# A change to a kernel

A Trainium2 kernel in Tile. Each change is traced through the code before it is run; then its result is given, and at the end why.

## The inputs

From the reference program:

~~~python
D_MODEL = 1024
BATCH = 1
SEQ = 1024
DEPTH = 2
GRID_W = 64
CTX_LEN = 256
MIX_WIDTH = D_MODEL
F_GROUPS = 4
F_CH = MIX_WIDTH // 2 // F_GROUPS
F_WIDTH = F_GROUPS * F_CH
H_DIFF = 4
DH = MIX_WIDTH // 2 // H_DIFF // 2
DV = 2 * DH
QK_WIDTH = H_DIFF * 2 * DH
ATT_WIDTH = H_DIFF * DV
F0 = 0
Q0 = F0 + F_WIDTH
K0 = Q0 + QK_WIDTH
V0 = K0 + QK_WIDTH
G0 = V0 + ATT_WIDTH
EVEN_IN = G0 + MIX_WIDTH
CONV_WIDTH = MIX_WIDTH
CONV_K = 3
ODD_IN = 4 * CONV_WIDTH
N_EVEN = (DEPTH + 1) // 2
N_ODD = DEPTH // 2
ROPE_BASE = 10000.0
Q_BLOCK = 128
EPS = 1e-6
ATTN_SCALE = DH ** -0.5
kernel_name = "hybrid_fourier_diffattn_shortconv_dit"
_drawn_inputs = setup_inputs
def setup_inputs(seed: int = 0) -> dict:
    key = jax.random.key(seed)
    ks = jax.random.split(key, 20)
    f32 = jnp.float32
    D = D_MODEL
    nrm = lambda k, shape, s: (jax.random.normal(k, shape, f32) * s)
    return {
        "x": nrm(ks[0], (BATCH, SEQ, D), 1.0),
        "c": nrm(ks[1], (BATCH, D), 1.0),
        "ctx": nrm(ks[2], (BATCH, CTX_LEN, D), 1.0),
        "c_ctx": nrm(ks[3], (D,), 1.0),
        "norm_g": 1.0 + nrm(ks[4], (DEPTH, D), 0.02),
        "ada_w": nrm(ks[5], (DEPTH, D, 3 * D), D ** -0.5),
        "ada_b": nrm(ks[6], (DEPTH, 3 * D), 0.01),
        "even_w_in": nrm(ks[7], (N_EVEN, D, EVEN_IN), D ** -0.5),
        "even_q_norm": 1.0 + nrm(ks[8], (N_EVEN, DH), 0.02),
        "even_k_norm": 1.0 + nrm(ks[9], (N_EVEN, DH), 0.02),
        "even_lambda_q1": nrm(ks[10], (N_EVEN, DH), 0.1),
        "even_lambda_k1": nrm(ks[11], (N_EVEN, DH), 0.1),
        "even_lambda_q2": nrm(ks[12], (N_EVEN, DH), 0.1),
        "even_lambda_k2": nrm(ks[13], (N_EVEN, DH), 0.1),
        "even_subln": 1.0 + nrm(ks[14], (N_EVEN, DV), 0.02),
        "even_w_out": nrm(ks[15], (N_EVEN, MIX_WIDTH, D), MIX_WIDTH ** -0.5),
        "odd_w_in": nrm(ks[16], (N_ODD, D, ODD_IN), D ** -0.5),
        "odd_conv_w": nrm(ks[17], (N_ODD, CONV_K, CONV_WIDTH), CONV_K ** -0.5),
        "odd_w_out": nrm(ks[18], (N_ODD, CONV_WIDTH, D), CONV_WIDTH ** -0.5),
    }
def setup_inputs(seed=0):
    import zlib
    import numpy as np
    out = dict(_drawn_inputs(seed))
    spreads = {}
    factors = {'even_q_norm': 8.0,
     'even_k_norm': 8.0,
     'even_lambda_q1': 8.0,
     'even_lambda_q2': 3.592,
     'even_subln': 7.583}
    for name, (base, spread) in spreads.items():
        noise = np.random.default_rng([zlib.crc32(name.encode()), seed]).standard_normal(out[name].shape)
        drawn = base * np.exp(spread * noise) if base else spread * noise
        out[name] = __import__('jax').numpy.asarray(drawn.astype(out[name].dtype))
    for name, factor in factors.items():
        out[name] = (out[name] * factor).astype(out[name].dtype)
    return out
~~~

## The kernel

This version passes the check below. Parts that the changes do not touch are left out, as marked.

~~~python
from contextlib import ExitStack
import numpy as np
import concourse.bass as bass
import concourse.tile as tile
from concourse import mybir
F32 = mybir.dt.float32
F32R = mybir.dt.float32r
AF = mybir.ActivationFunctionType
ALU = mybir.AluOpType
AX = mybir.AxisListType
PSUM = bass.MemoryType.PSUM
ENG = mybir.EngineType
MANUAL = {ENG.PE, ENG.DVE, ENG.Activation, ENG.Pool}
P = 128
D = 1024
DV = 128
T = 1024
TC = 256
KT = 8
NTC = TC // P
NK = NTC + T // P
NKEY = NK * P
# ... lines 23 to 25 left out
NB = 512
POOLK = 256
S_C, S_G, S_B, S_CW, S_SUB, S_QG, S_KG, S_L = 0, 16, 32, 80, 104, 105, 169, 233
S_N = 489
def block_kernel(tc, A):
# ... lines 31 to 40 left out
    def cls(*names):
        for n in names:
            pools.pop(n)[0].__exit__(None, None, None)
    f32 = lambda t: t.bitcast(F32)
    hsl = [slice(0, NB), slice(NB, T)]
    halves = lambda t: [t[:, h] for h in hsl]
    def part(src, o, eng):
        nc.scalar.copy(out=o[:, 0, :], in_=src)
# ... lines 49 to 85 left out
    def ada_load(L, j):
        ts = []
        for q in range(2):
            t = adap.tile([P, 4, NB], F32, name="ada_raw", bufs=3)
            nc.sync.dma_start(out=t, in_=A["ada"][L, j, q])
            ts.append(t)
# ... lines 92 to 100 left out
    def ada_ev(ps, n=NB):
        ev = post.tile([P, NB], F32, name="ada_ev", tag="o", bufs=4)
        nc.scalar.copy(out=ev[:, :n], in_=ps[:, :n])
# ... lines 104 to 110 left out
    def ada_use(L, j, p3, ks=None):
        n = p3.shape[2]
        bb = S_B + 24 * L
        if j < 4:
            ks = ks or slice(2 * j, 2 * j + 2)
            nk = ks.stop - ks.start
            nc.vector.tensor_tensor(
                out=shiftc[L][:, ks, :n], in0=p3[:, 0:nk, :],
                in1=small[:, bb + ks.start:bb + ks.stop].unsqueeze(2).broadcast_to([P, nk, n]), op=ALU.add)
# ... lines 120 to 126 left out
        else:
            ks = slice(4 * (j - 4), 4 * (j - 4) + 4)
            nc.vector.tensor_tensor(
                out=gate[L][:, ks], in0=p3[:, :, 0],
                in1=small[:, bb + 16 + 4 * (j - 4):bb + 16 + 4 * (j - 4) + 4], op=ALU.add)
    wpools = [[wp, 6]]
    wq, W, wsrc = [], [], []
    def wraw():
        if wsrc:
            raw = wp.tile([P, P * KT], F32, name="wraw", bufs=2)
            nc.sync.dma_start(out=raw, in_=wsrc.pop(0))
            wq.append(raw)
    def whalf(raw, w, c, eng):
        nc.scalar.copy(out=w[0][:, c], in_=raw[:, c])
        eng.tensor_tensor(out=w[1][:, c], in0=raw[:, c], in1=f32(w[0][:, c]), op=ALU.subtract)
    def wtiles():
        pool, nhi = wpools[0]
        wpools.append(wpools.pop(0))
        W.append(tuple(pool.tile([P, P * KT], F32R, name=q, bufs=nhi) for q in ("whi", "wlo")))
        return W[-1]
    def wnext(n=1, eng=nc.vector):
        for _ in range(n):
            if not wq:
                return
            whalf(wq.pop(0), wtiles(), slice(0, P * KT), eng)
            wraw()
# ... lines 153 to 166 left out
        ps = pst.tile([P, 8], F32, name="ps_ss", tag="t", bufs=2)
# ... lines 168 to 187 left out
    def rms_rows(dg, n, pool, tag):
        psr = ps_rows(dg, n)
        r = pool.tile([P, NB], F32, name="r", tag=tag[0], bufs=tag[1])
        nc.scalar.copy(out=r[:, :n], in_=psr[:, :n])
        return r
    def modulated(xs, n, L, ks, col, pool, tag, bufs, eng):
        hs = []
        for k in ks:
# ... lines 196 to 199 left out
            nc.scalar.copy(out=hi, in_=x)
            hs.append((hi, pool.tile([P, n], F32R, name="hlo", tag=tag, bufs=bufs)))
# ... lines 202 to 222 left out
    kd = tc.dram_tile((2, NH, P, NK, P), F32, name="kd")
    qd = tc.dram_tile((2, NH, P, KT, P), F32, name="qd")
    vd = tc.dram_tile((NH, P, NK, P), F32, name="vd")
    def proj_step(ps, tt, c, k):
        if tt < NTC:
            hh, hl = (a[:, tt * P:(tt + 1) * P] for a in HC[k])
        else:
            half, o = divmod(tt - NTC, 4)
            hh, hl = (a[:, o * P:(o + 1) * P] for a in H[half][k])
        whi, wlo = (w[:, (k % 2) * NB:(k % 2 + 1) * NB] for w in W[4 * c + k // 2])
        nc.tensor.matmul(ps, lhsT=hh, rhs=whi, start=k == 0, stop=False)
        nc.tensor.matmul(ps, lhsT=hl, rhs=whi, start=False, stop=False)
        nc.tensor.matmul(ps, lhsT=hh, rhs=wlo, start=False, stop=k == KT - 1)
    jobs, cols = [], []
    def tick(q=None):
        q = jobs if q is None else q
        if q:
            q.pop(0)()
    def proj_tok(tt, c, at=()):
        ps = acc.tile([P, NB], F32, name="ps_tok", tag="acc", bufs=6)
        for k in range(KT):
            if k in at:
                tick()
            if k == 7:
                tick(cols)
            proj_step(ps, tt, c, k)
        return ps
# ... lines 250 to 262 left out
    def qk_a(ps, w, tt, kn=None):
        kn = kn or qk_scaled(ps, qk_norm(ps))
        k3 = kn.rearrange("p (a d) -> p a d", d=64)
        ctx_ = w == 1 and tt < NTC
        if not ctx_:
            t = tt - NTC
# ... lines 269 to 283 left out
        return od, w, tt
    def qk_b(*a):
        jobs.append(lambda: qk_t(*a))
    def qk_t(od, w, tt):
# ... lines 288 to 291 left out
        nc.scalar.copy(out=th, in_=pt)
        tl = post.tile([P, NB], F32R, name="tl", tag="tl", bufs=2)
        nc.vector.tensor_sub(out=tl, in0=pt, in1=f32(th))
        for i, t in enumerate((th, tl)):
            dst = (qd, kd)[w][i, :, :, tt - NTC * (1 - w), :]
# ... lines 297 to 305 left out
    for k in range(2):
        araw.append(adap.tile([P, KT, 2 * P], F32, name="ada_raw", bufs=3))
# ... lines 308 to 311 left out
    for k in range(KT):
        t = hcp.tile([P, TC], F32, name="xc", tag="hc", bufs=17)
        nc.sync.dma_start(out=t, in_=A["ctxT"][k])
        xc.append(t)
    first = [2, 3, 4, 5, 0, 1]
    accs = [acc.tile([P, NB], F32, name="ps_tok", tag="acc", bufs=6) for _ in first]
    fins = []
# ... lines 319 to 372 left out
    ps = token_sums([a0], NB)
# ... lines 374 to 377 left out
    raw, w = wq.pop(0), wtiles()
# ... lines 379 to 398 left out
    def ada_next():
        psa = ada_ps()
        a = araw.pop(0)
# ... lines 402 to 404 left out
    def w_split():
        raw, w = wq.pop(0), wtiles()
# ... lines 407 to 414 left out
    araw.append(ada_load(0, 3))
# ... lines 416 to 420 left out
    x_next(1)
    ctx_next(1)
    steps(0, 4, 5)
    steps(1, 0, 1)
    ev = ada_next()
    w_split()
    steps(1, 2)
    load_x(1)
    nc.sync.dma_start(out=rope, in_=A["rope"])
    wraw()
    wraw()
    ada_col(0, 2, ev)
    x_next(2)
    sq1, a1 = squares_sum(xs[1], NB, post)
    for k in range(KT):
        sq1(k)
    ctx_next(2)
    steps(1, 3, 4, 5)
    steps(2, 0, 1)
    ev = ada_next()
    steps(2, 2)
    ps1 = token_sums([a1], NB)
    d1 = diag(ps1, NB)
    w_split()
    ada_col(0, 3, ev)
    x_next(3)
    steps(2, 3)
    rows[1] = rms_rows(d1, NB, post, ("tl", 2))
    rope_gains(1)
    x_scale(1, 0, 1, 2, 3)
    x_hi(1, 0, 1, 2, 3)
    x_lo(1, 0, 1)
    steps(2, 4, 5)
    steps(3, 0, 1)
    s8 = qk_norm(accs[0])
    ctx_next(3)
    kn = [qk_scaled(accs[0], s8)]
    x_scale(1, 4, 5)
    x_hi(1, 4, 5)
    x_lo(1, 2, 3)
    s8 = qk_norm(accs[1])
    x_scale(1, 6, 7)
    x_hi(1, 6, 7)
    x_lo(1, 4, 5)
    kn.append(qk_scaled(accs[1], s8))
    x_lo(1, 6, 7)
    qa = [qk_a(accs[0], 1, first[0], kn.pop(0))]
    steps(3, 2, 3, 4, 5)
    wnext()
    rope_gains(0)
    wnext()
    man.__exit__(None, None, None)
    man = tc.manual_schedule(engines={ENG.PE})
    man.__enter__()
    adas = [(0, 4), (0, 5)] + [(1, j) for j in range(6)]
    evs, sums = [], []
    alds = []
    def ada_m(half, np_=0):
        if half == 0 and adas:
            evs.append((*adas.pop(0), post.tile([P, NB], F32, name="ada_sum", tag="o", bufs=4), alds.pop()))
            if adas:
                alds.append(ada_load(*adas[0]))
        if not evs:
            return
        s, ts = evs[-1][2:]
        for i in range(4):
            k = i + 4 * half
            if i >= 4 - np_:
                nc.scalar.activation(out=ts[half][:, i, :], in_=ts[half][:, i, :], func=AF.Copy, scale=cs[:, k, 0:1])
                G.tensor_tensor(out=s, in0=s, in1=ts[half][:, i, :], op=ALU.add)
            elif k:
                V.scalar_tensor_tensor(out=s, in0=ts[half][:, i, :], scalar=cs[:, k, 0:1], in1=s, op0=ALU.mult,
                                       op1=ALU.add)
            else:
                V.tensor_scalar(out=s, in0=ts[0][:, 0, :], scalar1=cs[:, 0, 0:1], scalar2=None, op0=ALU.mult)
        if half:
            sums.append(evs.pop()[:3])
    def ada_c(L, j, s):
        ps2 = pst.tile([P, 4], F32, name="ps_col", tag="t", bufs=2)
        for b in range(4):
            nc.tensor.matmul(ps2[:, b:b + 1], lhsT=s[:, b * P:(b + 1) * P], rhs=ones[:, 0:1], start=True, stop=True)
        ada_use(L, j, ps2.unsqueeze(2))
    def ada_step(n):
        if n % 2 and sums:
            cols.append(lambda a=sums.pop(): ada_c(*a))
    for i, tt in enumerate(first):
        qk_b(*(qa.pop(0) if qa else qk_a(accs[i], 1, tt, kn.pop(0) if kn else None)))
    for tt in range(len(first), NK):
        qk_b(*qk_a(proj_tok(tt, 0, (6,) if tt > len(first) + 1 else ()), 1, tt))
    wnext(2)
    for tt in range(NK):
        if tt == 1:
            wnext(2)
        ada_step(tt)
        if tt == 0:
            alds.append(ada_load(*adas[0]))
        ps = proj_tok(tt, 1, (4,))
        ada_m(tt % 2)
        v = post.tile([P, NB], F32, name="vo", tag="o", bufs=4)
        nc.scalar.copy(out=v, in_=ps)
        nc.sync.dma_start(out=vd[:, :, tt, :].rearrange("h p d -> p h d"),
# ... lines 522 to 536 stand in the diff
        tt = lambda out, x, y, op: nc.gpsimd.tensor_tensor(out=out, in0=x, in1=y, op=op)
        if p == 5:
            src = s1()
            tt(src, b[:, lo], b[:, hi], ALU.add)
            tt(b[:, lo], b[:, lo], a[:, lo], ALU.subtract)
            tt(a[:, lo], src, a[:, lo], ALU.subtract)
            if (g, 2) in done:
                tt(a[:, hi], a[:, hi], a[:, lo], ALU.subtract)
        else:
            src = {1: a[:, lo], 2: a[:, hi], 6: a[:, lo], 7: b[:, lo], 4: b[:, hi], 3: a[:, hi]}[p]
        w = out(src, eng or (nc.gpsimd if p in (4, 7) else nc.vector))
        if p == 2 and (g, 5) in done:
            tt(a[:, hi], a[:, hi], a[:, lo], ALU.subtract)
        done.add((g, p))
        return w
    def quarters(ps, w, x, start, mid=None):
        for k in range(4):
            if mid and k == mid[0]:
                mid[1]()
            a, b = (w[:, i, k * P:(k + 1) * P] for i in range(2))
# ... lines 557 to 568 stand in the diff
    arena = [at0.tile([P, 8 * NB], F32R, name=f"arena{i}") for i in range(2)]
    v0 = at0.tile([P, NKEY], F32, name="v0", bufs=1)
    EO = [[arena[i // 2][:, (2 * (i % 2) + q) * T:(2 * (i % 2) + q + 1) * T].rearrange("p (n c) -> p n c", n=2)
           for q in range(2)] for i in range(4)]
    ge = opn("ge", "right")
    ftab = opn("ftab", "right")
    NQ2 = NB // 2
    tabs = ftab.tile([P, 4, 2, 2, NQ2], F32R, name="tabs")
    nc.gpsimd.dma_start(out=tabs, in_=A["dft"])
    ftx = ftab.tile([P, NQ2 + 2], F32R, name="ftx")
    nc.gpsimd.dma_start(out=ftx, in_=A["dftx"])
    zrow, alt = ftx[:, 0:NQ2], ftx[:, NQ2:NQ2 + 2]
    cht = ftab.tile([P, 4, P], F32R, name="cht")
    nc.gpsimd.dma_start(out=cht, in_=A["dftc"])
    fx = opn("fx", "right")
    for n in range(2):
        eo = []
        for m in (n, n + 2):
            psa = pf.pop(0) if pf else proj_tok(NTC + m, 3)
            a = fx.tile([P, NB], F32, name="fa", bufs=1)
            nc.scalar.copy(out=a, in_=psa)
            psb = pf.pop(0) if pf else proj_tok(NTC + m + 4, 3)
            for i, op in enumerate((ALU.add, ALU.subtract)):
                e = fx.tile([P, NB], F32, name=f"fe{i}", bufs=2)
                nc.vector.tensor_tensor(out=e, in0=a, in1=psb, op=op)
                eo.append(e)
        ea, oa, eb, ob = eo
        us = [v0[:, 0:NB], ea, v0[:, NB:T], oa]
        add = lambda o, a, b, op=ALU.add: nc.vector.tensor_tensor(out=o, in0=a, in1=b, op=op)
        row = lambda o, a: nc.vector.tensor_copy(out=o[0:1, :], in_=a[0:1, :])
        add(us[0], ea, eb)
        add(ea, ea, eb, ALU.subtract)
        add(us[2], oa, ob, ALU.subtract)
        if n == 0:
            row(us[2], ea)
            row(ea, oa)
        add(oa, oa, ob)
        if n == 0:
            row(oa, ob)
        for (h, l), u in zip(EO, us):
            nc.scalar.copy(out=h[:, n, :], in_=u)
            nc.vector.tensor_sub(out=l[:, n, :], in0=u, in1=f32(h[:, n, :]))
    cls("fx")
    fev = opn("fev", "right")
    fod = tc.dram_tile((4, P, T), F32, name="fod")
    def split(pool, src, n, name, bufs=1):
        hi = pool.tile([P, n], F32R, name=name + "h", bufs=bufs)
        nc.scalar.copy(out=hi, in_=src)
        lo = pool.tile([P, n], F32R, name=name + "l", bufs=bufs)
        nc.vector.tensor_sub(out=lo, in0=src, in1=f32(hi))
        return hi, lo
    def fft_a(g):
        cs_ = slice(g * P, (g + 1) * P)
        pc = acc.tile([P, NB], F32, name="ps_gc", tag="acc", bufs=6)
        ps = acc.tile([P, NB], F32, name="ps_gs", tag="acc", bufs=6)
        p5 = pst.tile([P, 8], F32, name="ps_g5", tag="t", bufs=2)
        for i in range(4):
            pp = (pc, ps)[i // 2][:, (i % 2) * NQ2:(i % 2 + 1) * NQ2]
            for n in range(2):
                xh, xl = (x[:, n, cs_] for x in EO[i])
                th, tl = tabs[:, i, 0, n], tabs[:, i, 1, n]
                nc.tensor.matmul(pp, lhsT=xh, rhs=th, start=n == 0, stop=False)
                nc.tensor.matmul(pp, lhsT=xh, rhs=tl, start=False, stop=False)
                nc.tensor.matmul(pp, lhsT=xl, rhs=th, start=False, stop=i > 0 and n == 1)
            if i == 0:
                for x, last in zip(EO[2], (False, True)):
                    nc.tensor.matmul(pp, lhsT=x[:, 0, cs_], rhs=zrow, start=False, stop=last)
                for n in range(2):
                    for q in range(2):
                        nc.tensor.matmul(p5[:, 0:2], lhsT=EO[0][q][:, n, cs_], rhs=alt, start=n == 0 and q == 0,
                                         stop=n == 1 and q == 1)
        ch, cl = split(fev, pc, NB, "gc", 1)
        sh, sl = split(fev, ps, NB, "gs", 1)
        dh, dl = split(fev, p5[:, 0:2], 2, "g5", 2)
        return g, ch, cl, sh, sl, dh, dl
    def fft_b(g, ch, cl, sh, sl, dh, dl):
        p6 = pst.tile([P, 8], F32, name="ps_f5", tag="t", bufs=2)
        mid = fev.tile([P, 2], F32, name="mid", bufs=2)
        pe, po = (pst.tile([P, NB], F32, name=n, tag="t", bufs=2) if g == 3 else
                  acc.tile([P, NB], F32, name=n, tag="acc", bufs=6) for n in ("ps_fe", "ps_fo"))
        for pp, a, b, i, n in ((p6, dh, dl, 0, 2), (pe, ch, cl, 0, NB), (po, sh, sl, 2, NB)):
            nc.tensor.matmul(pp[:, :n], lhsT=cht[:, i], rhs=a, start=True, stop=False)
            nc.tensor.matmul(pp[:, :n], lhsT=cht[:, i + 1], rhs=a, start=False, stop=False)
            nc.tensor.matmul(pp[:, :n], lhsT=cht[:, i], rhs=b, start=False, stop=True)
            if n == 2:
                nc.vector.tensor_copy(out=mid, in_=p6[:, 0:2])
        e = fev.tile([P, NB], F32, name="fee", bufs=1)
        nc.scalar.copy(out=e, in_=pe)
        fo = ge.tile([P, T], F32, name="fo", bufs=2)
        for h, op in enumerate((ALU.subtract, ALU.add)):
            nc.vector.tensor_tensor(out=fo[:, h * NB:(h + 1) * NB].rearrange("p (c s) -> p s c", s=2),
                                    in0=e.rearrange("p (s c) -> p s c", s=2),
                                    in1=po.rearrange("p (s c) -> p s c", s=2), op=op)
        nc.vector.tensor_copy(out=fo[:, NB:NB + 1], in_=mid[:, 0:1])
        fos[g] = fo
        gated(g)
    sgd = tc.dram_tile((NH, P, T), F32, name="sgd")
    fos, sgs, last = {}, {}, []
    def gated(f):
        if f in fos:
            for h in [h for h in range(2) if (f, h) in sgs]:
                o = fos[f][:, hsl[h]]
                nc.gpsimd.tensor_tensor(out=o, in0=o, in1=sgs.pop((f, h)), op=ALU.mult)
                nc.gpsimd.dma_start(out=fod[f, :, hsl[h]], in_=o)
    def gate_out(f, half, s, src):
        nc.scalar.activation(out=s, in_=src, func=AF.Silu)
        last[:] = [s]
        if f < 4:
            sgs[f, half] = s
            gated(f)
        else:
            nc.sync.dma_start(out=sgd[f - 4, :, hsl[half]], in_=s)
    def gate_half(f, half):
        ps = acc.tile([P, NB], F32, name="ps_feat", tag="acc", bufs=6)
        whi, wlo = W[16 + f]
        for k in range(KT):
            a, b = whi[:, k * P:(k + 1) * P], wlo[:, k * P:(k + 1) * P]
            nc.tensor.matmul(ps, lhsT=a, rhs=H[half][k][0], start=k == 0, stop=False)
            nc.tensor.matmul(ps, lhsT=a, rhs=H[half][k][1], start=False, stop=False)
            nc.tensor.matmul(ps, lhsT=b, rhs=H[half][k][0], start=False, stop=k == KT - 1)
        gate_out(f, half, ge.tile([P, NB], F32, name="sg", bufs=2), ps)
    graws, gops, gdone, gbanks, gouts = {}, {}, set(), {}, {}
    def gload(g):
        if g < 3:
            graws[g] = []
            for i in range(2):
                t = wp.tile([P, KT * P], F32, name="graw", tag="wlo", bufs=6)
                nc.sync.dma_start(out=t, in_=A["wg"][2 + 2 * g + i])
                graws[g].append(t)
    def gop(g, p, eng=None):
        gops[g, p] = wpart(g, p, graws[g], gdone, lambda: ge.tile([P, NB], F32, name="s1", bufs=1),
                           lambda src, e: part(src, wp.tile([P, 2, NB], F32R, name="gop", tag="whi", bufs=6), e), eng)
    def gate_product(g, p):
        bank = "ZXZYXYXX"[p]
        if p in (1, 5, 2):
            gbanks[g, bank] = acc.tile([P, NB], F32, name="ps" + bank, tag="acc", bufs=6)
        quarters(gbanks[g, bank], gops.pop((g, p)), GB[p], p in (1, 5, 2))
        X, Y_, Z = (gbanks.get((g, i)) for i in "XYZ")
        f = 2 + 2 * g
        new = lambda: go.tile([P, NB], F32, name="go", bufs=5) if go else ge.tile([P, NB], F32, name="sg", bufs=2)
        if p in (1, 6):
            t = gouts[g, p] = new()
            nc.scalar.copy(out=t, in_=X)
        elif p in (2, 3):
            t = gouts.pop((g, {2: 1, 3: 6}[p]))
            nc.vector.tensor_tensor(out=t, in0=t, in1=(Z, Y_)[p - 2], op=ALU.add)
            gate_out(f, p - 2, t, t)
        elif p == 7:
            t = new()
            nc.scalar.copy(out=t, in_=X)
            nc.vector.tensor_tensor(out=t, in0=t, in1=Y_, op=ALU.add)
            gate_out(f + 1, 1, t, t)
        elif p == 4:
            gate_out(f + 1, 0, new(), X)
    tk = []
    def g_diff(t, k, a, b, eng):
        x, y = H[a][k[0]], H[b][k[1]]
        tt = lambda i, j, op: eng.tensor_tensor(out=t, in0=i, in1=f32(j), op=op)
        tt(f32(x[0]), y[0], ALU.subtract)
        tt(t, x[1], ALU.add)
        tt(t, y[1], ALU.subtract)
    def g_less(k, half, eng):
        x = H[half][k + 4]
        eng.tensor_tensor(out=tk[k], in0=f32(x[0]), in1=tk[k], op=ALU.subtract)
        eng.tensor_tensor(out=tk[k], in0=tk[k], in1=f32(x[1]), op=ALU.add)
    def quarter_of(t):
        return [t[:, k * T:(k + 1) * T].rearrange("p (i t) -> p i t", i=2) for k in range(4)]
    GB = {1: H[0][:4], 2: H[0][4:], 3: H[1][4:], 7: H[1][:4]}
    GE = (nc.vector, nc.vector, nc.vector, nc.gpsimd)
    def t3():
        for k in range(4):
            u = v0[:, hsl[k % 2]]
            g_diff(u, (k, k + 4), 1, 1, GE[k])
            nc.scalar.copy(out=H[1][k][0], in_=u)
            GE[k].tensor_tensor(out=H[1][k][1], in0=u, in1=f32(H[1][k][0]), op=ALU.subtract)
    go = None
    gload(0)
    gload(1)
    for i in range(2):
        tk += halves(wp.tile([P, T], F32, name="tk", tag="wraw", bufs=2))
    for k in range(4):
        g_diff(tk[k], (k, k), 1, 0, GE[k])
    gate_half(0, 1)
    cur = fft_a(0)
    for g, fh in ((1, (1, 1)), (2, (0, 0)), (3, (1, 0))):
        gate_half(*fh)
        fft_b(*cur)
        cur = fft_a(g)
        if g == 1:
            t3()
            gop(0, 1)
            gop(1, 1)
            gop(0, 5)
    gate_product(0, 1)
    gate_product(1, 1)
    fft_b(*cur)
    cls("fev", "ftab")
    go = opn("go", "right")
    t4 = go.tile([P, 8 * NB], F32R, name="t4")
    qs = [quarter_of(t) for t in (*arena, t4)]
    GB.update({5: [(q[:, 0, :], q[:, 1, :]) for q in qs[0]], 6: [(q[:, 0, :], q[:, 1, :]) for q in qs[1]],
               4: [(q[:, 0, :], q[:, 1, :]) for q in qs[2]]})
    for k in range(4):
        part(tk[k], qs[0][k], GE[k])
    gop(0, 6)
    for k in range(4):
        g_less(k, 1, GE[k])
        part(tk[k], qs[1][k], GE[k])
    gop(0, 2)
    gop(0, 7)
    gop(1, 5)
    for k in range(4):
        g_less(k, 0, GE[k])
        part(tk[k], qs[2][k], GE[k])
    order = [(0, 5), (0, 6), (0, 2), (0, 7), (1, 5), (0, 4), (1, 6), (0, 3), (1, 7), (1, 2),
             (2, 1), (1, 4), (2, 5), (2, 6), (1, 3), (2, 7), (2, 2), (2, 4), (2, 3)]
    ahead = order[5:]
    for n, (g, p) in enumerate(order):
        if ahead:
            q = ahead.pop(0)
            gop(*q)
            if q[1] == 3:
                gload(q[0] + 2)
        gate_product(g, p)
    nc.scalar.activation(out=l2[:, 0:1], in_=last[0][:, 0:1], func=AF.Exp)
    cls("go", "ge", "w", "h")
    man.__exit__(None, None, None)
    man = tc.manual_schedule(engines=MANUAL)
    man.__enter__()
    cls("acc")
    wp = opn("w")
    wpools = [wp]
    assert not wq and not wsrc and len(W) == 18, (len(wq), len(wsrc), len(W))
    del W[:]
    wsrc += [A["wo0"][f] for _ in range(2) for f in range(KT)]
    def w0half(i, eng=nc.gpsimd):
        if i == 0:
            W.append([])
        src = wq[0][:, i * NB:(i + 1) * NB]
        W[-1].append(part(src, wp.tile([P, 2, NB], F32R, name="wop", bufs=4), eng))
        if i == 1:
            wq.pop(0)
            wraw()
    def w0next(eng=nc.gpsimd):
        if wq:
            w0half(0, eng)
            w0half(1, eng)
    wraw()
    wraw()
    at1 = opn("at1")
    sco = opn("sco", space=PSUM)
    yao = opn("yao", "right")
    pp = opn("pp", "right")
    av = opn("av", "right")
    Yh, Yl = [[None] * KT for _ in range(2)], [[None] * KT for _ in range(2)]
    CH = ((0, 512), (512, 512), (1024, 256))
    S = [sco.tile([P, 3 * NB], F32, name=f"S{m}") for m in range(2)]
    NG = 2 * NH
    NQ = 4 * NG
    preps, tiles, z0s, groups = {}, {}, {}, {}
    heads = [(v0, arena), (at1.tile([P, NKEY], F32, name="v1"),
                           [at1.tile([P, 2 * NKEY + T], F32R, name=f"kq{m}") for m in range(2)])]
    def att_prep(h, q):
        v, ksq = heads[h % 2]
        ks, qs, loads = [], [], []
        for m in range(2):
            rows = slice(64 * m, 64 * m + 64)
            kk, qq = [ksq[m][:, i * NKEY:(i + 1) * NKEY] for i in range(2)], ksq[m][:, 2 * NKEY:2 * NKEY + T]
            for i in range(2):
                loads.append(lambda t=qq[64 * i:64 * i + 64, :], src=qd[i, h, rows]: q.dma_start(
                    out=f32(t), in_=src.rearrange("p t d -> p (t d)")))
            for i in range(2):
                for j in range(2):
                    loads.append(lambda t=kk[i][64 * j:64 * j + 64, :], src=kd[i, h, rows]: q.dma_start(
                        out=f32(t), in_=src.rearrange("p t d -> p (t d)")))
            ks.append(kk)
            qs.append(qq)
        loads.append(lambda: q.dma_start(out=v, in_=vd[h].rearrange("p t d -> p (t d)")))
# ... lines 847 to 859 left out
    def expo(i, m):
# ... lines 861 to 867 left out
        nc.scalar.activation(out=p, in_=S[m][:, :NKEY], func=AF.Exp, bias=tiles.pop((i, m, "nm")), accum_out=z)
        tiles[i, m] = (p, z)
    def combine(i):
        p0, z0 = tiles[i, 0]
        p1, z1 = tiles.pop((i, 1))
# ... lines 873 to 882 left out
    def turn(i, c):
        n = min(4, NK - 4 * c)
# ... lines 885 to 889 left out
        at = av.tile([P, NB], F32, name="aT", bufs=4)
        nc.scalar.copy(out=at[:, :n * P], in_=pt[:, :n * P])
        groups[i, c] = at
    def values(i):
        g, j = divmod(i, 4)
        v = preps[i // 8][2]
        ps = pst.tile([P, NB], F32, name="ps_av", tag="t", bufs=2)[:, :P]
        for k in range(NK):
            nc.tensor.matmul(ps, lhsT=groups[i, k // 4][:, (k % 4) * P:(k % 4 + 1) * P],
                             rhs=v[:, k * P:(k + 1) * P], start=k == 0, stop=k == NK - 1)
        if j == 0:
            o = av.tile([P, 4, P], F32, name="o", bufs=2)
            ss = av.tile([P, 4], F32, name="ss", bufs=2)
            sg = av.tile([P, NB], F32, name="sga", bufs=2)
            nc.sync.dma_start(out=sg, in_=sgd[g // 2, :, (g % 2) * NB:(g % 2 + 1) * NB])
            groups[g, "f"] = [o, ss, sg]
# ... lines 906 to 912 left out
    def fin_a(g, eng=nc.gpsimd):
        o, ss, _ = groups[g, "f"]
        z0 = z0s.pop(g)
# ... lines 916 to 921 left out
    def fin_b(g):
        f, half = NH + g // 2, g % 2
        o, _, sg = groups.pop((g, "f"))
# ... lines 925 to 928 left out
        nc.vector.scalar_tensor_tensor(out=y, in0=pt, scalar=g08, in1=sg, op0=ALU.mult, op1=ALU.mult)
        yh = yao.tile([P, NB], F32R, name="yh", tag="y", bufs=16)
        nc.scalar.copy(out=yh, in_=y)
# ... lines 932 to 937 left out
    def proj_feat2(w, half, at={}):
        ps = acc.tile([P, NB], F32, name="ps_feat", tag="acc", bufs=6)
# ... lines 940 to 947 left out
    def fo_load(half, new, ypool, ytag):
        src, ys = {}, {}
        for g2 in (0, 2):
            st = new(g2)
            yt = [ypool.tile([P, T], F32R, name="yfo", tag=ytag, bufs=4) for _ in range(2)]
# ... lines 953 to 957 left out
    def fo_split(half, src, ys, g, eng):
# ... lines 959 to 961 left out
        else:
            nc.scalar.copy(out=yh, in_=src[g])
# ... lines 964 to 968 left out
    for i in range(NQ):
        if i % 8 == 0 and i // 8 + 1 < NH:
            loads = att_prep(i // 8 + 1, nc.sync)
        if i % 8 > 1:
            for _ in range(min(3, len(loads))):
                loads.pop(0)()
# ... lines 975 to 995 left out
        if i == 4:
            fo = fo_load(0, lambda g2: av.tile([P, T], F32, name="src", bufs=2), pp, "yfo")
# ... lines 998 to 1014 left out
    pend.append(proj_feat2(W[1], 0))
# ... lines 1016 to 1020 left out
    x1d = tc.dram_tile((KT, P, T), F32, name="x1d")
    def out0(half, f, ps):
        hs = hsl[half]
        xr = mp.tile([P, NB], F32, name="xr", bufs=2)
        nc.sync.dma_start(out=xr, in_=A["xT"][f, :, hs])
        if half == 0:
            x1.append(halves(xp.tile([P, T], F32, name="x1", tag="x1", bufs=KT)))
# ... lines 1028 to 1033 left out
        else:
# ... lines 1035 to 1038 left out
            else:
                ssq[half].append(s)
# ... lines 1041 to 1047 left out
    pend.append(proj_feat2(W[2], 0))
# ... lines 1049 to 1053 left out
    vv = mp.tile([P, T], F32, name="vv")
    fo = fo_load(1, lambda g2: f32(arena[0][:, g2 // 2 * T:g2 // 2 * T + T]), pp, "p0")
# ... lines 1056 to 1058 left out
    def bop(p, x, k, eng=None, tt=True):
        q = [*x[k], *x[k + 4 if p not in (1, 5) else k]]
        if tt:
# ... lines 1062 to 1064 left out
        o = arena[p - 1][:, k * T:(k + 1) * T].rearrange("p (i t) -> p i t", i=2) if p < 3 else \
# ... lines 1066 to 1072 left out
    def wload(g):
        if g < NGR:
            raws[g] = []
            for i in range(2):
                pool = (wp, w2)[g % 2]
                t = pool.tile([P, KT * P], F32, name="wraw", bufs=2)
# ... lines 1079 to 1082 left out
                raws[g].append(t)
    def wop(g, p, eng=None):
        pool = wpools[0]
        wpools.append(wpools.pop(0))
        wops[g, p] = wpart(g, p, raws[g], done, lambda: w2.tile([P, NB], F32, name="s1", bufs=1),
# ... lines 1088 to 1092 left out
    def product(g, p, mid=None, later=False):
# ... lines 1094 to 1096 left out
            banks[g, bank] = acc.tile([P, NB], F32, name="ps" + bank, bufs={"X": 3, "Y": 2, "Z": 1}[bank])
        quarters(banks[g, bank], wops.pop((g, p)), [(x[:, 0, :], x[:, 1, :]) for x in B[p]], start, mid)
# ... lines 1099 to 1104 left out
    def finish1(g, p):
        ct, gated = divmod(g, 2)
        X, Y_, Z = (banks.get((g, i)) for i in "XYZ")
        if p == 1:
            if g == 1:
                us[g] = [mp.tile([P, NB], F32, name="y", tag="x1ss", bufs=2) for _ in range(2)]
            elif gated:
                us[g] = halves(xp.tile([P, T], F32, name="y", tag="x1", bufs=KT))
            else:
                i = ct % 2
                if ubuf[i] is None:
                    ubuf[i] = at0.tile([P, T], F32, name="u", tag="v0", bufs=1) if i == 0 else \
                        xp.tile([P, T], F32, name="u", tag="x1", bufs=KT)
                us[g] = halves(ubuf[i])
        h0, h1 = us[g]
        if p == 1:
            nc.scalar.copy(out=h0, in_=X)
# ... lines 1122 to 1125 left out
        elif p == 6:
            nc.scalar.copy(out=h1, in_=X)
        elif p == 7:
            c = part22[g] = mp.tile([P, NB], F32, name="c22", tag="xr", bufs=2)
            nc.scalar.copy(out=c, in_=X)
# ... lines 1131 to 1135 left out
        elif p == 3:
# ... lines 1137 to 1139 left out
            nc.vector.tensor_tensor(out=h1, in0=h1, in1=part22.pop(g), op=ALU.mult)
            if gated:
                nc.vector.tensor_mul(out=h1, in0=h1, in1=vv[:, NB:T])
                ysd.append(us[g])
# ... lines 1144 to 1146 left out
    def conv(ct, u):
        cw = [small[:, S_CW + 3 * ct + i:S_CW + 3 * ct + i + 1] for i in range(3)]
        for h in hsl:
# ... lines 1150 to 1160 left out
    def place(g, i, half):
        if g == 16:
            return ubuf[1 - i][:, hsl[half]]
# ... lines 1164 to 1166 left out
    def finish2(g, p):
        f = 2 * (g - 16)
        X, Y_, Z = (banks.get((g, i)) for i in "XYZ")
        def take(ps, i, q):
            if q not in xres:
                xr = xres[q] = place(g, q[0] - f, q[1])
                nc.sync.dma_start(out=xr, in_=x1d[q[0], :, hsl[q[1]]])
# ... lines 1174 to 1176 left out
            if i:
                nc.sync.dma_start(out=A["out"][q[0], :, hsl[q[1]]], in_=xr)
# ... lines 1179 to 1200 left out
    assert sorted(order) == [(g, p) for g in range(NGR) for p in range(1, 8)]
    for half in range(2):
        y0(half)
        for f in range(KT):
# ... lines 1205 to 1209 left out
            if pend:
                ps = pend.pop(0)
# ... lines 1212 to 1222 left out
            if half == 1 and f == 1:
                r = vv[:, NB:T]
                nc.scalar.copy(out=r, in_=ps_rows(dg, NB))
# ... lines 1226 to 1248 left out
    def hi(p, k):
        o = B[p][k] = hB.tile([P, 2, NB], F32R, name=f"B{p}", bufs=4)
        nc.scalar.copy(out=o[:, 0, :], in_=x1[k + 4 * (BSRC[p] // 2)][BSRC[p] % 2])
# ... lines 1252 to 1307 left out
    for n, (g, p) in enumerate(order):
# ... lines 1309 to 1314 left out
        while wn < min(n + LEAD + 1, len(order)):
# ... lines 1316 to 1333 left out
def _constants():
# ... lines 1335 to 1348 left out
    for i, fn in enumerate((np.cos, np.cos, np.sin, np.sin)):
# ... lines 1350 to 1352 left out
        t.append([q.reshape(2, P, 256).transpose(1, 0, 2) for q in _split(m)])
# ... lines 1354 to 1362 left out
def _layout(i):
    x = {k: np.asarray(v) for k, v in i.items()}
    d = {}
    d["xT"] = x["x"][0][_PERM].T.reshape(8, P, T)
    d["ctxT"] = x["ctx"][0].T.reshape(8, P, TC)
    col = lambda v: v.reshape(-1, P).T
    rep = lambda v: np.broadcast_to(v.reshape(1, -1), (P, v.size))
    cc = np.stack([x["c"][0], x["c_ctx"]], 1).reshape(8, P, 2).transpose(1, 0, 2).reshape(P, 16)
    cw = x["odd_conv_w"][0].T.reshape(8, P, 3).transpose(1, 0, 2).reshape(P, 24)
# ... lines 1372 to 1392 left out
def kernel(**inputs):
# ... lines 1394 to 1400 left out
    A["out"] = nc.dram_tensor("out_0_dram", (KT, P, T), F32, kind="ExternalOutput").ap()
# ... lines 1402 to 1404 left out
    o = r.results[0]["out_0_dram"].reshape(D, T)
    out = np.empty((1, T, D), np.float32)
    out[0, _PERM] = o.T
    return out
~~~

## The check

Each version is built for the chip and then run in the instruction-level simulator with its race detector on. The run must end, and the outputs must be finite and agree with the reference within bounds. A version can fail by a data race, a semaphore race, a deadlock, NaN or inf, wrong values, a read of memory that it has not written, or a refusal by the build. The simulator fills memory that was never written with NaN and refuses most reads of bytes that still belong to an earlier tile. Tile gives a tile its slot at its first write; tiles of one tag take their slots in the order in which the code first writes them, while other ready work may be reordered; a deadlock over slots is found when the kernel is built.

## Change 1, to the kernel above

~~~diff
--- before.py
+++ after.py
@@ -522,15 +522,21 @@
                           in_=v.rearrange("p (h d) -> p h d", h=NH))
     wnext(2)
     lam()
+    pf = []
     for tt in range(NTC, NK):
         if tt == NTC + 1:
             wnext(2)
-        if len(fins) > 2:
+        if tt == NK - 3:
+            wnext(3)
+        if len(fins) > 2 - (tt > NK - 3):
             qk_b(*fins.pop(0))
         ada_step(tt)
         fins.append(qk_a(proj_tok(tt, 2, (5,)), 0, tt))
         ada_m(tt % 2, 2)
-    wnext(3)
+        if tt >= NK - 3:
+            if tt > NK - 3:
+                qk_b(*fins.pop(0))
+            pf.append(proj_tok(NTC + (0, 4, 2)[tt - NK + 3], 3, (5,)))
     def wpart(g, p, ab, done, s1, out, eng=None):
         lo, hi = hsl
         a, b = ab
@@ -557,12 +563,11 @@
             nc.tensor.matmul(ps, lhsT=a, rhs=x[k][0], start=start and k == 0, stop=False, skip_group_check=not start)
             nc.tensor.matmul(ps, lhsT=a, rhs=x[k][1], start=False, stop=False, skip_group_check=not start)
             nc.tensor.matmul(ps, lhsT=b, rhs=x[k][0], start=False, stop=k == 3, skip_group_check=not start)
-    pf = []
-    ada_step(1)
-    for m in (0, 4, 2):
+    while fins:
         qk_b(*fins.pop(0))
-        pf.append(proj_tok(NTC + m, 3, (5,)))
-    assert not (adas or evs or sums or jobs or cols or fins)
+    while jobs:
+        tick()
+    assert not (adas or evs or sums or cols)
     wnext(2)
     cls("post", "hc", "ada")
     at0 = opn("at0", "right")
~~~

### Trace

1. Hunks in order.
 - `pf = []` moves ahead of the query loop.
 - `if tt == NK - 3: wnext(3)` replaces the `wnext(3)` after the loop. It touches tags `wraw`, `whi` and `wlo` in pool `wp`, and the list `W`.
 - The threshold on `fins` drops from 2 to 1 for `tt > NK - 3`.
 - At the tail of `tt >= NK - 3`, an extra `qk_b` (not on the first such trip) and `pf.append(proj_tok(NTC + (0, 4, 2)[tt - NK + 3], 3, (5,)))` are added. They touch `acc` banks, `jobs`, `cols` and `W[12..15]`.
 - The second hunk removes `ada_step(1)` and the old `pf` loop, drains `fins` and `jobs`, and shortens the assertion.

2. `fins` and `jobs`, with NTC = 2 and NK = 10. The lengths of `fins` after the append are 1, 2, 3 for tt = 2, 3, 4. Trips 5, 6 and 7 each pop one and append one, leaving 3.
 At tt = 7 the popped job is ticked in `proj_tok(7, 2, (5,))`, so the tick inside the first `pf` projection finds an empty list, and `if q:` guards that.
 At tt = 8, 3 > 1 pops one, which is ticked in the query projection. The append makes 3, the tail pops to 2, and the `pf` projection ticks that job. At tt = 9, 2 > 1 pops to 1, the append makes 2, and the tail pops to 1.
 After the loop one entry remains; `while fins` queues it and `while jobs` runs it before `cls("post", "hc", "ada")`. Were earlier jobs left over? The key loop queues 10 and ticks at tt = 8 and 9, leaving 8; the ten value trips tick the rest. The lists end empty.

3. Does losing `ada_step(1)` strand a sum? `adas` holds 8 entries. The value loop's ten trips finish five pairs; query trips (2,3), (4,5) and (6,7) finish three more. At tt = 8, `adas` and `evs` are both empty, so `ada_m` returns. The eighth sum appears at tt = 7, `ada_step(9)` moves it to `cols`, and `proj_tok(9, 2, ...)` ticks it at k = 7. The removed call had nothing to do, so this closes.

4. PSUM. Could the held `pf` banks starve tag `acc`, `bufs=6`? From tt = 7, after query 7, the first writes run `pf[0]`, query 8, `pf[1]`, query 9, `pf[2]`: at most three held plus these query tiles, five in all. The next projection is `proj_tok(NTC + 6, 3)`, a sixth. By then `fa` and the add/subtract read `pf[0]` and `pf[1]`, with no later projection needed first. The order (0, 4, 2) still matches the `pf.pop(0)` consumers: m = 0, then m + 4 = 4, then m = 2. No shortage here.

5. Who writes `W[12..15]` before the moved projections? `proj_step` takes `W[4 * c + k // 2]`; c = 3 with k = 0..7 gives W[12], W[13], W[14], W[15]. The count before the value loop's first trip must be at least 8, since c = 1 reads W[7]. Then `wnext(2)` at tt == 1, `wnext(2)` after that loop and `wnext(2)` at tt == 3 bring it to at least 14, and the moved `wnext(3)` to at least 17. So the Python index exists, and the splits stand before the reads. Names are not the trouble; slots are the next question.

6. Which slots do these tiles get? `wpools = [[wp, 6]]`, and `wtiles` makes `pool.tile([P, P * KT], F32R, name=q, bufs=nhi)` for `whi` and `wlo`: six slots per tag. The later `graw` (`tag="wlo", bufs=6`) and `gop` (`tag="whi", bufs=6`) show the same six. Whether left-out lines append a second pool to `wpools` is not shown; every printed line has W in `wp`.
 A count of 8 before the value loop gives this sequence with six slots:
 - W[6], W[7] after the key loop reuse W[0], W[1].
 - W[8], W[9] at value trip 1 reuse W[2], W[3].
 - W[10], W[11] after the value loop reuse W[4], W[5].
 - W[12], W[13] at query trip 3 reuse W[6], W[7].
 - The old `wnext(3)` after the query loop, W[14], W[15], W[16], reuses W[8], W[9], W[10], whose last readers had just been emitted.
 The old placement fits six slots exactly, and a total of 17, then 18 with the last `wnext(2)` clipped by `if not wq`, matches `len(W) == 18`.

7. Now the new order at tt = 7. `wnext(3)` asks for slots for W[14], W[15] and W[16], held by W[8], W[9] and W[10]. These are read by every c = 2 projection:
 - `proj_tok(7, 2)` reads them.
 - `proj_tok(8, 2)` and `proj_tok(9, 2)`, emitted later, read them too.
 So W[8] is released only after `proj_tok(9, 2)`. In between stands `proj_tok(NTC + 0, 3)`, whose k = 4 and 5 matmuls read W[14] and k = 6 and 7 read W[15].

8. Could the PE stream be rearranged so that `proj_tok(8, 2)` and `proj_tok(9, 2)` run ahead? The region is under `tc.manual_schedule(engines={ENG.PE})`, so TensorE keeps the code's order. The Trainium skill's TensorE page also states that matmuls start and complete in program order, with only weight loads pulled ahead. The wait therefore blocks the later query projections.
 The cycle: the matmul of `pf[0]` at k = 4 waits for the ScalarE copy that writes W[14]; that copy waits for the slot of W[8]; W[8] waits for the matmuls of `proj_tok(9, 2)`; those stand behind the k = 4 matmul in the PE order.

9. Does the finding depend on the starting count? W[8..11] are all still to be read by trips 8 and 9 while W[12..15] must all be written for trip 7's `pf`. That is eight live pairs against six slots per tag, whatever the early count. Freeing a slot earlier does not apply, because these W tiles are read later. Only an unseen second pool of at least two pairs would break it.

10. Remaining places. `wraw` inside `wnext` uses two raw slots; the raw tiles of the moved splits stall behind the same writes but add no new cause. The drained `qk_t` at the end writes the query tiles to `qd` before `post` closes. No operand of a new kind appears, so the hardware rules have nothing new to refuse.

11. Weighing. The `fins`, `jobs`, `ada` and `acc` changes all close. The moved `wnext(3)` with the c = 3 projection inside the query loop forms a slot cycle, certain on every schedule given six `whi`/`wlo` slots and the fixed PE order. The forecast is a deadlock, expected to be found when the kernel is built; the doubt left is a weight pool added in the left-out lines.

Verdict before the run: it deadlocks (chance of passing: 12 in 100).

### Result

The version deadlocked.

~~~text
DeadlockException: Deadlock detected!
Tile wraw_1766 (needed by I-1767, InstDMACopy from kernel.py::137) is waiting for a slot of tag 'wraw' (without tag= or offset=, a tile's tag is its name) of pool 'w' (bufs=2); all of that tag's slots are held by wraw_1530, wraw_1536.
Tile whi_1762 (needed by I-1764, InstTensorCopy from kernel.py::140) is waiting for a slot of tag 'whi' (without tag= or offset=, a tile's tag is its name) of pool 'w' (bufs=6); all of that tag's slots are held by whi_1032, whi_1038, whi_1457, whi_1463, whi_1526, whi_1532.
If the tiles on a line above must be live at the same time, raise bufs= for their tag or give some of them another tag.
  line 1407, in kernel: with tile.TileContext(nc, schedule_with_timeline_sim=True) as tc:
~~~

## Trying a fix

Steps 7 and 8 found it: whi_1762 is W[14], and its six holders are W[8] to W[13]. The line `if tt == NK - 3:` with `wnext(3)` set it off. Only the k = 4 to 7 half must wait for the last query projection.

~~~diff
--- before.py
+++ after.py
@@ -239,7 +239,8 @@
         if q:
             q.pop(0)()
-    def proj_tok(tt, c, at=()):
-        ps = acc.tile([P, NB], F32, name="ps_tok", tag="acc", bufs=6)
-        for k in range(KT):
+    def proj_tok(tt, c, at=(), ps=None, ks=range(KT)):
+        if ps is None:
+            ps = acc.tile([P, NB], F32, name="ps_tok", tag="acc", bufs=6)
+        for k in ks:
             if k in at:
                 tick()
@@ -527,6 +528,4 @@
         if tt == NTC + 1:
             wnext(2)
-        if tt == NK - 3:
-            wnext(3)
         if len(fins) > 2 - (tt > NK - 3):
             qk_b(*fins.pop(0))
@@ -537,5 +536,6 @@
             if tt > NK - 3:
                 qk_b(*fins.pop(0))
-            pf.append(proj_tok(NTC + (0, 4, 2)[tt - NK + 3], 3, (5,)))
+            pf.append(proj_tok(NTC + (0, 4, 2)[tt - NK + 3], 3, (3,), ks=range(4)))
+    wnext(3)
     def wpart(g, p, ab, done, s1, out, eng=None):
         lo, hi = hsl
@@ -566,4 +566,6 @@
     while fins:
         qk_b(*fins.pop(0))
+    for ps, m in zip(pf, (0, 4, 2)):
+        proj_tok(NTC + m, 3, (5,), ps, range(4, KT))
     while jobs:
         tick()
~~~

Inside the query loop each `pf` projection now reads only W[12] and W[13], so six slots suffice; W[14] to W[16] take slots whose readers all stand earlier on TensorE. Three accumulation groups stay open, each in its own `acc` bank, as the six in `accs` already do, and held plus query banks make five. The last queued job is ticked in the first second half. The remaining risk is a buffer count in a left-out line. Chance of passing: 87 in 100.

The patched version passed the check.

The run confirms that the build and the check accept the split; the patched version was not run on a chip. The patch cures the slot cycle. It gives up part of the change: the k = 4 to 7 halves and `wnext(3)` stand after the query loop, while the k = 0 to 3 halves stay in it. Matching the ids to W[8] to W[14] rests on a starting count of 8 from left-out lines, so it is likely rather than shown.

## Why change 1 failed

When the first reader of a new tile comes up in code order, the six slots of its tag must cover that tile and the tiles first written before it that are still to be read. The rule comes from `bufs=nhi` in `wtiles` together with `tc.manual_schedule(engines={ENG.PE})`, and the message bears it out. Before change 1, `wnext(3)` and every c = 3 projection stood after the query loop, so the last readers of the reused slots came first.

On a chip. The build stops while the instructions are being ordered, so no program exists and nothing reaches a chip.

The trace in hindsight. Steps 7 and 8 decided it, with step 9's count of eight live pairs against six slots; all three hold. The last sentence of step 9 sets its bound too low for two pools in use from W[8] on: `wtiles` takes the pools in turn, so the second would have to hold four of the eight pairs. The starting count of 8 in step 6 rested on left-out lines, as did the single pool. The message agrees with the pool and its six slots, and the pairing of the ids fits that count. Step 10's view that the raw tiles add no new cause agrees with the `wraw` line. The patched version keeps the order of the list changes that steps 2 and 3 found to close, and it passed.

To carry over. When a weight prefetch and its first reader are moved into a loop on an engine kept in code order, count the tiles of the tag that later trips still read, and check that a free slot exists before that reader.
